# A change to a kernel

A Trainium2 kernel in Tile. Each change is traced through the code before it is run; then its result is given, and at the end why.

## The inputs

From the reference program:

~~~python
D_MODEL = 2048
BATCH = 1
SEQ = 256
DEPTH = 1
MIX_WIDTH = D_MODEL
ATTN_WIDTH = MIX_WIDTH // 2
CONV_WIDTH = MIX_WIDTH - ATTN_WIDTH
HEAD_DIM = 128
N_HEADS = ATTN_WIDTH // HEAD_DIM
CONV_GROUP = 128
N_CONV_GROUPS = CONV_WIDTH // CONV_GROUP
CONV_K = 3
IN_WIDTH = 3 * ATTN_WIDTH + 3 * CONV_WIDTH
MOBA_BLOCK = 256
MOBA_TOPK = 3
Q_CHUNK = 32
D_FF = 5632
FFN_CONV_K = 3
EPS = 1e-6
NEG_INF = -1e30
kernel_name = "hybrid_moba_shortconv_convffn_block"
_drawn_inputs = setup_inputs
def setup_inputs(seed: int = 0) -> dict:
    key = jax.random.key(seed)
    ks = jax.random.split(key, 20)
    f32 = jnp.float32
    nrm = lambda k, shape, s: jax.random.normal(k, shape, f32) * s
    gain = lambda k, shape: 1.0 + 0.02 * jax.random.normal(k, shape, f32)
    return {
        "x": jax.random.normal(ks[0], (BATCH, SEQ, D_MODEL), f32),
        "c": jax.random.normal(ks[1], (BATCH, D_MODEL), f32),
        "w_ada": nrm(ks[2], (DEPTH, D_MODEL, 6 * D_MODEL), 0.5 * D_MODEL ** -0.5),
        "b_ada": nrm(ks[3], (DEPTH, 6 * D_MODEL), 0.02),
        "norm1_g": gain(ks[4], (DEPTH, D_MODEL)),
        "w_in": nrm(ks[5], (DEPTH, D_MODEL, IN_WIDTH), D_MODEL ** -0.5),
        "q_norm_g": gain(ks[6], (DEPTH, HEAD_DIM)),
        "k_norm_g": gain(ks[7], (DEPTH, HEAD_DIM)),
        "conv_w": nrm(ks[8], (DEPTH, CONV_K, CONV_WIDTH), CONV_K ** -0.5),
        "conv_b": nrm(ks[9], (DEPTH, CONV_WIDTH), 0.02),
        "attn_out_g": gain(ks[10], (DEPTH, ATTN_WIDTH)),
        "conv_out_g": gain(ks[11], (DEPTH, CONV_WIDTH)),
        "w_out": nrm(ks[12], (DEPTH, MIX_WIDTH, D_MODEL), MIX_WIDTH ** -0.5),
        "norm2_g": gain(ks[13], (DEPTH, D_MODEL)),
        "w_ffn_up": nrm(ks[14], (DEPTH, D_MODEL, 2 * D_FF), D_MODEL ** -0.5),
        "ffn_conv_w": nrm(ks[15], (DEPTH, FFN_CONV_K, 2 * D_FF), FFN_CONV_K ** -0.5),
        "ffn_conv_b": nrm(ks[16], (DEPTH, 2 * D_FF), 0.02),
        "w_ffn_down": nrm(ks[17], (DEPTH, D_FF, D_MODEL), D_FF ** -0.5),
    }
def setup_inputs(seed=0):
    import zlib
    import numpy as np
    out = dict(_drawn_inputs(seed))
    spreads = {}
    factors = {'norm1_g': 7.366,
     'q_norm_g': 8.0,
     'k_norm_g': 8.0,
     'conv_b': 8.0,
     'attn_out_g': 8.0,
     'conv_out_g': 8.0,
     'norm2_g': 8.0,
     'ffn_conv_b': 8.0}
    for name, (base, spread) in spreads.items():
        noise = np.random.default_rng([zlib.crc32(name.encode()), seed]).standard_normal(out[name].shape)
        drawn = base * np.exp(spread * noise) if base else spread * noise
        out[name] = __import__('jax').numpy.asarray(drawn.astype(out[name].dtype))
    for name, factor in factors.items():
        out[name] = (out[name] * factor).astype(out[name].dtype)
    return out
~~~

## The kernel

This version passes the check below. Parts that the changes do not touch are left out, as marked.

~~~python
from contextlib import ExitStack
import concourse.bass as bass
import concourse.tile as tile
from concourse import mybir
from concourse.masks import make_identity
from concourse._compat import with_exitstack
F32 = mybir.dt.float32
F32R = mybir.dt.float32r
AF = mybir.ActivationFunctionType
ALU = mybir.AluOpType
AX = mybir.AxisListType
P = 128
D = 2048
S = 256
NK = D // P
ATT = 1024
HD = 128
NH = 8
DFF = 5632
EPS = 1e-6
SCALE = HD ** -0.5
NEG = -1e30
SH1, SC1, G1, SH2, SC2, G2 = range(6)
CFG = {'plan': [['a', 0, 6], ['b', 0, 6],
          ['x', [6, 7, 8, 9, 10, 11, 12, 13, 14, 15, 16, 17, 18, 19, 20, 21],
           [[0, 1, 2, 3], [4, 5, 6, 7], [8, 9, 10, 11]], [[0, 'A'], [1, 'A'], [0, 'B'], [1, 'B']],
           [[0, 1, 2, 3], [0, 1, 2, 3], [1, 3], [1, 3], [1, 3], [1, 3], [0, 0, 1, 1, 2, 2, 3, 3], [1, 3], [1, 3],
            [1, 3], [1, 3], [0, 0, 1, 1, 2, 2, 3, 3], [1, 3], [1, 3], [1, 3], [1, 3]]]],
 'last': 14,
 'gate_rows': [4, 5, 13, 16, 19, 29, 30, 35, 40, 44, 57, 61, 67, 76, 80, 82],
 'unit_act': [0, 1, 2, 3, 4, 5, 6, 7],
 'join': [[9, 13], [16, 20]],
 'ada': [[0, 2, 256, False, 0, 5], [2, 0, 2048, False, 26, 22], [5, 0, 2048, False, 40, 32],
         [0, 8, 512, True, 11, 12], [3, 8, 512, False, 55, 7], [4, 0, 1024, False, 23, 22], [0, 4, 512, True, 4, 6],
         [0, 12, 512, False, 17, 4], [1, 4, 512, False, 3, 7], [4, 12, 512, False, 67, 8], [1, 8, 1024, False, 9, 8],
         [1, 2, 256, True, 1, 2], [4, 8, 512, False, 64, 8], [3, 0, 1024, False, 46, 10]],
 'bufs': [42, 6, 6, 3, 3],
 'turns': [['c', 0, 2], ['v', 0, 2], ['g', 0, 2], ['x', 0, 2], ['q', 0, 2], ['q', 2, 4], ['c', 2, 4], ['k', 0, 4],
           ['g', 2, 4], ['x', 2, 4], ['x', 4, 8], ['v', 2, 4], ['g1', 4, 8], ['k1', 4, 8], ['v0', 4, 8], ['c', 4, 8],
           ['g0', 4, 8], ['v1', 4, 8], ['q1', 4, 8], ['q0', 4, 16], ['k0', 4, 8], ['k0', 8, 16], ['v0', 8, 16],
           ['q1', 8, 12], ['q1', 12, 16], ['k1', 8, 16], ['v1', 8, 16], ['c0', 8, 16], ['x0', 8, 16], ['g0', 8, 16],
           ['x1', 8, 16], ['c1', 8, 16], ['g1', 8, 16]],
 'fill': [[3, 12]],
 'fill_at': [0, 14, 11],
 'tr3': 0,
 'keep': {},
 'taps': [1, 0, 22],
 'sslag': 1,
 'split': 8,
 'heads': [2, 8, 8, 4, 5, 5, 4, 4],
 'head_steps': [1, 1, 2, 3, 5],
 'conv': [[1, 3, 3, 3, 5, 8, 8, 8], [1, 2, 3, 2, 2, 3, 5, 5]],
 'qk': [[3, 5], [3, 7]],
 'norms': [52, 55],
 'x1': 47,
 'fcols': 14,
 'vload': 17,
 'slag': [[1, 4], [1, 13]],
 'hold': [1, 1, 0],
 'evac': [1, 1, 1],
 'sq': [5, 8, 2],
 'tr': [4, 7, 3],
 'part': 2,
 'up': [0, 0, 1, 3],
 'gate': [15, 16, 23, 21],
 'cls': {'add': 2,
         'h2_rest': 1,
         'att_n': 1,
         'qk_norm': 0,
         'out_norm': 0,
         'cols': -1,
         'conv_q': 0,
         'att_q': -1,
         'up_gate': 2,
         'hold_a': 2,
         'spread': 1,
         'conv_m': 0,
         'ffn_cols': 0,
         'h_chunks': 1,
         'evac_a': 2,
         'evac_down': 0,
         'conv_p': 1,
         'up_conv': 2,
         'att_p': 0,
         'ss_part': 0,
         'up_sum': -1,
         'sq_out': -1,
         'att_s': -1,
         'tr_out': 1,
         'evac': 1,
         'qk_stat': 2,
         'load_x': 1,
         'att_t': 0,
         'att_o': 2,
         'gate_down': -1,
         'conv_g': 2,
         'conv_c': -1,
         'evac_in': 0,
         'qk_root': 0,
         'evac_out': -1,
         'bias': -1,
         'add_bias': -1,
         'up_silu': 2,
         'ss_cols': -1,
         'sum_rows': 1,
         'evac_sum': -1,
         'join_load': 1,
         'join_sum': 2,
         'up_taps': 2,
         'up_adds': 2},
 'up0': [[1, 2, 4], [0, 3, 4], [0, 2, 2], [1, 3, 5], [4, 5, 8], [6, 7, 9]],
 'la': 2,
 'near': 3,
 'h2_wide': 12,
 'direct': 4,
 'spill': [8, 3],
 'back': [-6, 12, 19, 19],
 'x_first': [1, 2, 3, 4, 6, 8, 9, 10, 11, 12, 13, 14, 18, 20, 21, 22, 26, 27, 30, 31, 34, 37, 42, 43, 44, 45, 47, 48,
             49, 50, 51, 53, 56, 60, 61, 62, 65, 66, 67, 69, 74, 80, 82],
 'h_act': True,
 'h_lag': 0,
 'hi_late': [1, 2, 3, 9, 11, 12, 17, 18, 19, 20, 22, 23, 28, 30, 31, 39, 42, 44, 45, 47, 49, 51, 53, 54, 56, 57, 59,
             61, 65, 66, 70, 71, 72, 76, 77, 78, 79, 80, 82, 83, 202, 203, 204, 207, 209, 210, 213, 217, 218, 220,
             222, 223, 224, 225, 226, 228],
 'first_hi': True,
 'cut': [4, 4, 4, 4],
 'fold': 4,
 'twos': [],
 'part_lead': [4, 3, 2],
 'leads': {(8, 'A'): [5, 3, 2],
           (4, 'A'): [5, 4, 3],
           (0, 'B'): [5, 3, 2],
           (20, 's'): [4, 3, 1],
           (12, 'A'): [6, 4, 4],
           (4, 'B'): [4, 3, 3],
           (6, 'B'): [4, 2, 2],
           (3, 'A'): [5, 3, 3],
           (13, 'B'): [3, 1, 1],
           (17, 's'): [3, 3, 3],
           (0, 'A'): [4, 3, 3],
           (5, 'A'): [5, 2, 1],
           (8, 'B'): [5, 4, 2],
           (7, 'A'): [4, 1, 1],
           (7, 'B'): [3, 2, 1],
           (9, 'B'): [4, 2, 1],
           (6, 'A'): [8, 1, 1],
           (11, 'B'): [5, 5, 1],
           (15, 's'): [4, 3, 3],
           (16, 's'): [7, 2, 2],
           (12, 'B'): [2, 1, 1],
           (5, 'B'): [4, 4, 3],
           (2, 'B'): [6, 4, 1],
           (3, 'B'): [4, 3, 3],
           (19, 's'): [4, 3, 1],
           (9, 'A'): [4, 4, 2],
           (10, 'A'): [4, 3, 3],
           (11, 'A'): [5, 4, 1],
           (10, 'B'): [4, 3, 2],
           (1, 'A'): [4, 3, 1],
           (14, 's'): [3, 2, 2],
           (2, 'A'): [4, 2, 1],
           (18, 's'): [5, 4, 2],
           (21, 's'): [4, 4, 2],
           (13, 'A'): [5, 4, 3],
           (1, 'B'): [5, 4, 2]},
 'far': None,
 'sums_lead': 2,
 'sums_first': [108, 170, 192, 104, 114, 205, 107, 198, 174, 206, 141, 166, 148, 184, 165, 92, 227, 185, 91, 140, 157,
                186, 155, 97, 221, 168, 194, 124, 219, 109, 126, 99, 135, 125, 156, 145, 179, 160, 137, 116, 98, 128,
                138, 154, 133, 180, 172, 217, 190, 89, 117, 132, 197, 167, 105, 207, 223, 211, 175, 213],
 'tail': [12, 13],
 'tail_at': [1, 1, 2, 4, 5, 5, 6, 6],
 'conv_taps': [],
 'ups': {21: [0, 0, 1, 1]}}
@with_exitstack
def tile_block(
    ctx: ExitStack,
    tc: tile.TileContext,
    x, c, w_ada, b_ada, norm1_g, w_in, q_norm_g, k_norm_g, conv_w, conv_b,
    attn_out_g, conv_out_g, w_out, norm2_g, w_up, fcw, fcb, w_down, out,
):
    nc = tc.nc
    mm = nc.tensor.matmul
    act = nc.scalar.activation
    V = nc.vector
    const = ctx.enter_context(tc.tile_pool(name="const", bufs=1))
    sb = ctx.enter_context(tc.tile_pool(name="sb", bufs=1))
    ps = ctx.enter_context(tc.tile_pool(name="ps", bufs=1, space=bass.MemoryType.PSUM))
    ctx.enter_context(tc.manual_schedule())
    def bank(name):
        return ps.tile([P, 512], F32, tag="b", bufs=8, name=name)
    N_T2K, N_T1K, N_RAW, N_HL, N_T4K = CFG["bufs"]
    def t2k(name, dt=F32):
        return sb.tile([P, 512], dt, tag="t2k", bufs=N_T2K, name=name)
    def t1k(name, dt=F32):
        return sb.tile([P, 256], dt, tag="t1k", bufs=N_T1K, name=name)
    def small(n, name):
        return sb.tile([P, n], F32, tag="small", bufs=16, name=name, padded_shape=[P, 32])
    def t4k(name, dt=F32):
        return sb.tile([P, 1024], dt, tag="t4k", bufs=N_T4K, name=name)
    def rows(t, srcs, queue):
        at = 0
        for src, r in srcs:
            queue.dma_start(t[at:at + r, :], src)
            at += r
    def by_p(v):
        return v.rearrange("(r p) -> r p", p=P)
    vcb = t1k("vcb")
    vc, vb, nb = vcb[:, :P], vcb[:, P:], 112
    rows(vc, [(by_p(c[0]), 16)], nc.scalar)
    rows(vb[16:], [(by_p(b_ada[0]), 96)], nc.scalar)
    ident = const.tile([P, P], F32, name="ident")
    make_identity(nc, ident)
    ones = const.tile([P, P], F32, name="ones")
    nc.vector.memset(ones, 1.0)
    onesr = const.tile([P, P], F32R, name="onesr")
    V.tensor_copy(onesr, ones)
    mask = const.tile([P, P], F32, name="mask")
    nc.gpsimd.memset(mask, 0.0)
    nc.gpsimd.affine_select(out=mask, in_=mask, compare_op=ALU.is_ge, fill=NEG, base=0,
                            pattern=[[-1, P]], channel_multiplier=1)
    maskb, identb = (const.tile([P, P], mybir.dt.bfloat16, name=n) for n in ("maskb", "identb"))
    V.tensor_copy(maskb, mask)
    V.tensor_copy(identb, ident)
    rows(vb, [(by_p(norm1_g[0]), 16)], nc.gpsimd)
    def to_cols(v, n, name):
        p = bank("pv_" + name)
        nc.tensor.transpose(p[:, :n], v[:n, :], ident[:n, :n])
        t = const.tile([P, n], F32, name=name)
        act(t, p[:, :n], AF.Copy)
        return t
    def rsqrt_a(ss, n, scale):
        m, t = small(n, "rsm"), small(n, "rst")
        V.tensor_scalar(m, ss, scale, EPS, op0=ALU.mult, op1=ALU.add)
        act(t, m, AF.Sqrt)
        return m, t
    def rsqrt_b(r, m, t):
        V.reciprocal(out=r, in_=t)
        V.scalar_tensor_tensor(out=t, in0=r, scalar=-0.5, in1=r, op0=ALU.mult, op1=ALU.mult)
        V.tensor_tensor(out=t, in0=t, in1=m, op=ALU.mult)
        V.scalar_tensor_tensor(out=r, in0=t, scalar=1.5, in1=r, op0=ALU.add, op1=ALU.mult)
    def rsqrt(r, ss, n, scale):
        rsqrt_b(r, *rsqrt_a(ss, n, scale))
    pending, ready = [], []
    def want(issue, key=None):
        pending.append((issue, key))
    def load_next():
        if not pending:
            return
        issue, key = pending.pop(0)
        if isinstance(issue, Ada):
            issue.home()
            return
        t = sb.tile([P, 4, 512], F32, tag="raw", bufs=N_RAW, name="raw")
        issue(t)
        ready.append((key, t))
    def take(key):
        n = [k for k, _ in ready].index(key)
        return ready.pop(n)[1]
    def w_load(w, k0, nk, cols):
        def issue(t):
            if len(cols) == 1:
                a, n = cols[0]
                nc.sync.dma_start(
                    t[:, :nk, :n], w[0, k0 * P:(k0 + nk) * P, a:a + n].rearrange("(k p) f -> p k f", p=P))
            else:
                at = 0
                for a, n in cols:
                    nc.sync.dma_start(
                        t[:, :nk, at:at + n],
                        w[0, k0 * P:(k0 + nk) * P, a:a + n].rearrange("(k p) f -> p k f", p=P))
                    at += n
        return issue
    splits, halfway = [], []
    held = []
    def weight_sums(n):
        t = take(("w", n))
        V.tensor_tensor(out=t[:, 1::2], in0=t[:, 1:3], in1=t[:, 3:4].to_broadcast([P, 2, 512]), op=ALU.add)
        V.tensor_tensor(out=t[:, 2], in0=t[:, 1], in1=t[:, 2], op=ALU.add)
        V.tensor_tensor(out=t[:, 0], in0=t[:, 0], in1=t[:, 2], op=ALU.add)
        held.append(t)
    def split_hi(i, gate=None):
        half = slots[i][1]
        t = held.pop(0) if half == "B" else take(("w", i))
        n = {"A": 3, "B": 4}.get(half, half)
        if gate is not None:
            w = t[:, :n]
            V.tensor_tensor(out=w, in0=w, in1=gB[gate].unsqueeze(1).to_broadcast([P, n, 512]), op=ALU.mult)
        hi = sb.tile([P, 4, 512], F32R, tag="hi", bufs=N_HL, name="hi")
        act(hi[:, :n], t[:, :n], AF.Copy)
        halfway.append((t, hi, n))
    def split_lo():
        t, hi, n = halfway.pop(0)
        lo = sb.tile([P, 4, 512], F32R, tag="lo", bufs=N_HL, name="lo")
        V.tensor_tensor(out=lo[:, :n], in0=t[:, :n], in1=hi[:, :n].bitcast(F32), op=ALU.subtract)
        splits.append((hi, lo))
        load_next()
    csil = const.tile([P, NK], F32, name="csil")
    crep = const.tile([P, NK, 32], F32, name="crep")
    A1 = const.tile([P, NK], F32, name="A1")
    B1 = const.tile([P, NK], F32, name="B1")
    A2 = const.tile([P, NK], F32, name="A2")
    B2 = const.tile([P, NK], F32, name="B2")
    class Ada:
        def __init__(self, part, c0, n, pe):
            self.part, self.c0, self.n, self.pe = part, c0, n, pe
            self.rows = 2048 // n
            self.tiles = NK // self.rows
            self.nch = n // P
            self.acc = None
            self.two = []
            self.used = 0
            self.rows_done = False
        def want(self, r):
            a = self.part * D + self.c0 * P
            k0 = r * self.rows
            def issue(t):
                nc.sync.dma_start(self.view(t), w_ada[0, k0 * P:(k0 + self.rows) * P, a:a + self.n]
                                  .rearrange("(k p) f -> p k f", p=P))
            return issue
        def home(self):
            what = f"ada{self.part}_{self.c0}"
            self.acc = sb.tile([P, 4, 512], F32, tag="raw", bufs=N_RAW, name=what).rearrange("p a b -> p (a b)")
            nc.gpsimd.memset(self.acc, 0.0)
            a = self.part * D + self.c0 * P
            nc.gpsimd.dma_start(self.acc[0:1, :], b_ada[0:1, a:a + self.n])
        def view(self, t):
            return t.rearrange("p a b -> p (a b)").rearrange("p (k f) -> p k f", f=self.n)
# ... lines 329 to 347 left out
        def gate(self):
            return self.part in (G1, G2)
        def evac(self):
            assert self.used == self.tiles
            if self.pe:
                ev = t2k(f"adae{self.part}_{self.c0}")[:, :self.n]
                act(ev, self.acc, AF.Copy)
                self.acc = ev
# ... lines 356 to 368 left out
        def spread(self):
            assert self.rows_done
            i = int(self.part == G2)
            nc.gpsimd.dma_start(self.acc, gsum[i:i + 1, :].to_broadcast([P, D]))
            for f in range(4):
                gB[self.part, f] = self.acc[:, 512 * f:512 * f + 512]
# ... lines 375 to 402 left out
    gsum = nc.dram_tensor("gate_sums", (2, D), F32, kind="Internal").ap()
    gB = {}
    slots, tasks, extra = [], {}, {}
    def at(i, f, *a):
        tasks.setdefault(i, []).append((CFG["cls"].get(f.__name__, 0), f, a))
# ... lines 408 to 412 left out
    QK = ["q0", "k0", "v0", "q1", "k1", "v1"]
    CV = ["c0", "x0", "g0", "c1", "x1", "g1"]
    COL = {"q0": 0, "q1": 1, "k0": 2, "k1": 3, "v0": 4, "v1": 5, "g0": 6, "g1": 7, "c0": 8, "c1": 9,
           "x0": 10, "x1": 11}
    def halves(v):
        return v[:, :256], v[:, 256:]
    def mm_tok(key, hi, lo, kts, nk, first, last, by_t=False, halves=False):
# ... lines 420 to 434 left out
    def evac_in(f):
        if in_last.get(f) == now[0]:
            done.add(f)
        for t in range(2):
            p = mainp[f][t]
            if (f, t) not in pacc:
                pacc[f, t] = t2k(f"pa_{f}{t}")
                act(pacc[f, t], p, AF.Copy)
            else:
                V.tensor_tensor(out=pacc[f, t], in0=p, in1=pacc[f, t], op=ALU.add)
    in_last = {}
    slots_begun = []
    def pair_load(k, f):
        def issue(t):
            n = 1 if not slots_begun else 2
            slots_begun.append(f)
            for j in range(0, 2, n):
                nc.sync.dma_start(t.rearrange("p (k h) f -> p k (h f)", k=2)[:, j:j + n],
                                  w_in[0, (k + j) * P:(k + j + n) * P, COL[f] * 512:COL[f] * 512 + 1024]
                                  .rearrange("(k p) f -> p k f", p=P))
        return issue
# ... lines 456 to 468 left out
        def near(f, d):
            u = uses[f]
            n = u.index(i) + d
            return 0 <= n < len(u) and abs(u[n] - i) <= CFG["keep"].get(f, CFG["near"])
        def go(hi, lo, fs=fs, k=k, new=[not near(f, -1) for f in fs], end=[not near(f, 1) for f in fs]):
            m = 4 // len(fs)
            for h, f in enumerate(fs):
                mm_tok(f, hi[:, h::len(fs)], lo[:, h::len(fs)], [hT[k + j] for j in range(m)], m, new[h], end[h])
        def go_first(hi, lo, fs=fs, end=[not near(f, 1) for f in fs]):
            for f in fs:
                mainp[f] = [bank(f"m{f}{t}") for t in range(2)]
            for low in (False, True):
                for k in range(2):
                    for h, f in enumerate(fs):
                        for v in hT[k][:1 if low else 2]:
                            for t in range(2):
                                mm(mainp[f][t], v[:, t * P:(t + 1) * P], (lo if low else hi)[:, 2 * k + h],
                                   start=k == 0 and not low and v is hT[k][0], stop=low and k == 1 and end[0])
# ... lines 487 to 493 left out
    N_IN = len(slots)
    mixT = {}
    x1, x1T = {}, {}
    ss2 = const.tile([P, 4, 2], F32, name="ss2")
    rAC = {}
    def load_x():
        for t in range(2):
            for f in range(4):
                x1[t, f] = t2k(f"x1_{t}{f}")
                nc.sync.dma_start(x1[t, f], x[0, t * P:(t + 1) * P, f * 512:(f + 1) * 512])
    def evac_a(f):
        done.add("ea")
        for t in range(2):
            y = t2k(f"y{f}{t}")
            V.scalar_tensor_tensor(out=y, in0=mainp["A", f][t], scalar=rAC["A"][:, t:t + 1], in1=gB[G1, f],
                                   op0=ALU.mult, op1=ALU.mult)
            V.tensor_tensor(out=x1[t, f], in0=y, in1=x1[t, f], op=ALU.add)
    ya = {}
    def hold_a(f):
        assert ("A", f) in done
        for t in range(2):
            ya[t, f] = t2k(f"y{f}{t}")
            act(ya[t, f], mainp["A", f][t], AF.Copy, scale=rAC["A"][:, t:t + 1])
    def evac_out(f):
        assert ("C", f) in done
        done.add(f"ev{f}")
        for t in range(2):
            y = ya[t, f]
            V.scalar_tensor_tensor(out=y, in0=mainp["C", f][t], scalar=rAC["C"][:, t:t + 1], in1=y,
                                   op0=ALU.mult, op1=ALU.add)
            V.tensor_tensor(out=y, in0=y, in1=gB[G1, f], op=ALU.mult)
            V.tensor_tensor(out=x1[t, f], in0=y, in1=x1[t, f], op=ALU.add)
    def sq_out(f):
        assert f"ev{f}" in done
        done.add(f"sq{f}")
        for t in range(2):
            act(t2k("x1s"), x1[t, f], AF.Square, accum_out=ss2[:, f, t:t + 1])
    def rows_of(t, f):
        return out[0, t * P:(t + 1) * P, f * 512:(f + 1) * 512]
    def spill(f):
        assert f"sq{f}" in done and f"tr{f}" in done
        for t in range(2):
            nc.scalar.dma_start(rows_of(t, f), x1.pop((t, f)))
    def unspill(f):
        for t in range(2):
            x1[t, f] = t2k(f"x1_{t}{f}")
            nc.sync.dma_start(x1[t, f], rows_of(t, f))
    def tr_out(f):
        assert f"ev{f}" in done
        done.add(f"tr{f}")
        for h in range(2):
            p = bank(f"x1t{f}{h}")
            for k in range(2):
                for t in range(2):
                    nc.tensor.transpose(p[:, k * 256 + t * P:k * 256 + (t + 1) * P],
                                        x1[t, f][:, (2 * h + k) * P:(2 * h + k + 1) * P], ident)
            x1T[f * 2 + h] = t2k(f"x1T{f}{h}")
            act(x1T[f * 2 + h], p, AF.Copy)
    def ss_part():
        assert {"sq0", "sq1", "sq2"} <= done
        done.add("part")
        V.tensor_reduce(out=ss2[:, 3], in_=ss2[:, :3].rearrange("p f t -> p t f"), axis=AX.X, op=ALU.add)
        V.tensor_scalar(ss2[:, 3], ss2[:, 3], 1.0 / D, EPS, op0=ALU.mult, op1=ALU.add)
        act(small(2, "pre"), ss2[:, 3], AF.Sqrt)
# ... lines 558 to 560 left out
        def go(hi, lo, part=part, f=f, k=k, tf=n == len(seq) - 1):
            mm_tok((part, f), hi, lo, [mixT[k + j] for j in range(4)], 4, k % 8 == 0, k % 8 == 4, tf, (part, f) == ("C", 3))
            if k % 8 == 4:
                done.add((part, f))
# ... lines 565 to 575 left out
    N_OUT = len(slots)
# ... lines 577 to 584 left out
        def one(t, s, i):
            V.scalar_tensor_tensor(out=y[t][:, s], in0=g[i][:, :s.stop - s.start], scalar=r[:, t:t + 1], in1=gB[G1, f][:, s],
                                   op0=ALU.mult, op1=ALU.mult)
            if i == 2:
                V.scalar_tensor_tensor(out=ss2[:, 3, 1:2], in0=q[:, 1:2], scalar=1.0 / D, in1=ss2[:, 3, 1:2],
                                       op0=ALU.mult, op1=ALU.add)
            V.tensor_tensor(out=x1[t, f][:, s], in0=y[t][:, s], in1=x1[t, f][:, s], op=ALU.add)
            act(t2k("x1s")[:, s], x1[t, f][:, s], AF.Square, accum_out=q[:, i:i + 1])
        def root(t, i):
            V.scalar_tensor_tensor(out=m[:, t:t + 1], in0=q[:, i:i + 1], scalar=1.0 / D, in1=ss2[:, 3, t:t + 1],
                                   op0=ALU.mult, op1=ALU.add)
            act(nrm["t"][:, t:t + 1], m[:, t:t + 1], AF.Sqrt)
# ... lines 597 to 604 left out
    def diag(t):
        r = nrm["r"][:, t:t + 1]
        rsqrt_b(r, nrm["m"][:, t:t + 1], nrm["t"][:, t:t + 1])
        nrm["d", t] = t1k("n2d")[:, :P]
        V.tensor_scalar(nrm["d", t], ident, r, None, op0=ALU.mult)
# ... lines 610 to 624 left out
    def h2_rest(ks):
        h2_chunks(ks, rB[0])
    def h2_chunks(ks, rB):
        assert all((part, c) in done for part in (SC2, SH2) for c in ks)
# ... lines 629 to 661 left out
    def pair(t):
        return t.rearrange("p (k t) -> p k t", k=2)
# ... lines 664 to 713 left out
    def up_taps(grp, w):
        b, y, i = ub[grp][w], t2k(f"uy{grp}"), w * 44 + 2 * grp
        uy.setdefault(grp, []).append(y)
        zs = taps[grp, w] = [t2k("tap") for _ in range(2)]
        for j in range(2):
            s = slice(j * 256, j * 256 + 256)
            act(y[:, s], b[:, s], AF.Identity, bias=fcols[3][:, i + j:i + j + 1], scale=fcols[2][:, i + j:i + j + 1])
            for d in (1, 2):
                act(zs[d - 1][:, s], b[:, s], AF.Copy, scale=fcols[2 - d][:, i + j:i + j + 1])
        if w == 1:
            del ub[grp]
    def up_adds(grp, w):
        y, zs = uy[grp][w], taps.pop((grp, w))
        for d in (1, 2):
            V.tensor_tensor(out=pair(y)[:, :, d:], in0=pair(zs[d - 1])[:, :, :256 - d], in1=pair(y)[:, :, d:], op=ALU.add)
    def up_conv(grp, *ws):
        for w in ws or (0, 1):
            uy.setdefault(grp, []).append(t2k(f"uy{grp}"))
            conv3(ub[grp][w], uy[grp][w], fcols[:3], fcols[3], w * 44 + 2 * grp, 0)
        if not ws or ws[-1] == 1:
            del ub[grp]
    def up_silu(grp):
        act(uy[grp][0], uy[grp][0], AF.Silu)
    gW, gS, gA, gU = {}, {}, {}, {}
    def part_s(grp):
        g, q = gW[grp], t2k(f"gs{grp}")
        gv, qv = (v.rearrange("p (b t) -> p b t", b=4) for v in (g, q))
        V.tensor_tensor(out=qv[:, :2], in0=gv[:, 1:3], in1=gv[:, 3:4].to_broadcast([P, 2, P]), op=ALU.subtract)
        V.tensor_tensor(out=qv[:, 2], in0=gv[:, 2], in1=qv[:, 0], op=ALU.add)
        V.tensor_tensor(out=gv[:, 3], in0=gv[:, 0], in1=qv[:, 2], op=ALU.subtract)
        act(qv[:, 3], gv[:, 1], AF.Copy)
        gS[grp] = q
    rounded = {}
    def part_hi(grp, half):
        g = gS[grp] if half == "B" else gW[grp]
        rounded[grp] = t2k(f"gh{grp}", F32R)
        act(rounded[grp], g, AF.Copy)
    def part_lo(grp, half):
        g = gS.pop(grp) if half == "B" else gW.pop(grp)
        hi, lo = rounded.pop(grp), t2k(f"gl{grp}", F32R)
        V.tensor_tensor(out=lo, in0=g, in1=hi.bitcast(F32), op=ALU.subtract)
        v = [(hi[:, j * P:(j + 1) * P], lo[:, j * P:(j + 1) * P]) for j in range(4)]
        if half == "A":
            gA[grp] = v[0], v[3], v[2]
        elif half == "B":
            gU[grp] = v[3], v[1], v[2], v[0]
        else:
            for j in range(2):
                gT[2 * grp + j] = (hi[:, j * 256:(j + 1) * 256], lo[:, j * 256:(j + 1) * 256])
    def up_gate(grp):
        g, u = uy.pop(grp)
        V.tensor_tensor(out=g, in0=g, in1=u, op=ALU.mult)
        gW[grp] = g
    dacc = {}
    gated = {}
    def fold(f):
        return f >= CFG["fold"]
# ... lines 771 to 784 left out
    def gate_down(f):
        assert (G2, f) in gB
        done.add(f"gd{f}")
        for t in range(2):
            V.tensor_tensor(out=dacc[t, f], in0=dacc[t, f], in1=gB[G2, f], op=ALU.mult)
            V.tensor_tensor(out=x1[t, f], in0=dacc[t, f], in1=x1[t, f], op=ALU.add)
    scr = nc.dram_tensor("down_sums", (2, 8, P, 512), F32, kind="Internal").ap()
    begun, summed = set(), set()
    def evac_sum(seg, cp, j):
        p, y = mainp["U", seg, cp][j], t2k("pu")
        if j in CFG["unit_act"]:
            act(y, p, AF.Copy)
        else:
            V.tensor_copy(y, p)
        if (cp, j) in summed:
            nc.gpsimd.dma_start(scr[cp, j], y, accum_op=ALU.add)
        else:
            nc.gpsimd.dma_start(scr[cp, j], y)
        summed.add((cp, j))
        stored.append(cp)
    joined, stored = {}, []
    def join_load(cp):
        assert stored.count(cp) == 7 * (len(CFG["tail"][:1]) + sum(len(ph[2]) for ph in CFG["plan"] if ph[0] == "x"))
        joined[cp] = [t2k("ju") if (cp, j) in summed else None for j in range(8)]
        for j, y in enumerate(joined[cp]):
            if y is not None:
                nc.sync.dma_start(y, scr[cp, j])
# ... lines 812 to 824 left out
    STD = {(0, 0): 0, (0, 1): 1, (1, 0): 3, (1, 1): 7}
    USE = {"s": (0, 1, 3, 7), "A": (0, 1, 2), "B": (3, 4, 5, 6)}
# ... lines 827 to 843 left out
        def go(hi, lo):
            st = (gU if half == "B" else gA)[grp]
            for low in (False, True):
                for n, j in enumerate(USE[half]):
                    key, (a, b) = (seg, cp, j), st[n]
                    if low:
                        mm(bank_of(key), a, lo[:, n], start=False, stop=j in ends)
                    else:
                        mm(bank_of(key), a, hi[:, n], start=key not in begun, stop=False)
                        begun.add(key)
                        mm(bank_of(key), b, hi[:, n], start=False, stop=False)
        return go
    def bank_of(key):
        seg, cp, j = key
        m = mainp.setdefault(("U", seg, cp), {})
        if j not in m:
            m[j] = bank(f"u{j}")
        return m[j]
    UNITS = {grp for ph in CFG["plan"] if ph[0] == "x" for batch in ph[2] for grp in batch}
    def pair_w(grp, cp, half=None):
        def issue(t):
            if half == "A":
                w = w_down[0, :, cp * 1024:(cp + 1) * 1024]
                nc.sync.dma_start(t[:, :2].rearrange("p a b -> p (a b)"), w[2 * grp * P:(2 * grp + 1) * P])
                nc.sync.dma_start(t[:, 2], w[(2 * grp + 1) * P:(2 * grp + 2) * P, :512])
                return
            nc.sync.dma_start(t.rearrange("p (k h) f -> p k (h f)", k=2),
                              w_down[0, 2 * grp * P:(2 * grp + 2) * P, cp * 1024:(cp + 1) * 1024]
                              .rearrange("(k p) f -> p k f", p=P))
        return issue
    cut = [CFG["split"]]
    UP_SLOTS, LATE = [], set()
# ... lines 876 to 950 left out
                def between(k):
                    for m in range(places[i].count(k)):
                        if todo:
                            half_slot(*todo.pop(0))
# ... lines 955 to 987 left out
        def go(hi, lo, f=f, k=k, n=n):
            last = k + n == kb
            mm_tok(("D", f), hi, lo, [gT[k + j] for j in range(n)], n, k == ka, last, last, f == 3)
# ... lines 991 to 1013 left out
    def h_chunks(ks):
        assert all((part, k) in done for k in ks for part in (SC1, SH1))
        for k in ks[::2]:
            t, hi, lo = t2k("hf"), t2k(f"h{k}", F32R), t2k(f"hl{k}", F32R)
            for j in range(2):
                s = slice(j * 256, (j + 1) * 256)
                act(t[:, s], xnT[k // 2][:, s], AF.Identity, scale=A1[:, k + j:k + j + 1], bias=B1[:, k + j:k + j + 1])
                hT[k + j] = hi[:, s], lo[:, s]
            act(hi, t, AF.Copy)
            V.tensor_tensor(out=lo, in0=t, in1=hi.bitcast(F32), op=ALU.subtract)
# ... lines 1024 to 1048 left out
    ssq = const.tile([P, 32], F32, name="ssq")
    rqk = const.tile([P, 32], F32, name="rqk")
    ssA = const.tile([P, 2], F32, name="ssA")
    def col(which, t, h):
        return (h // 4) * 16 + (0 if which == "q" else 8) + t * 4 + h % 4
    def qk_stat(f):
        which, half = f[0], int(f[1])
        done.add(f + "s")
        assert f in done
        for t in range(2):
            y = t2k("sqj")
            for j in range(4):
                i = col(which, t, 4 * half + j)
                act(y[:, j * P:(j + 1) * P], pacc[f, t][:, j * P:(j + 1) * P], AF.Square,
                    accum_out=ssq[:, i:i + 1])
    def qk_rs(half):
        return ssq[:, 16 * half:16 * half + 16], rqk[:, 16 * half:16 * half + 16]
    rs = {}
    def qk_root(half):
        assert f"q{half}s" in done and f"k{half}s" in done
        rs[half] = rsqrt_a(qk_rs(half)[0], 16, 1.0 / HD)
    def qk_norm(half):
        rsqrt_b(qk_rs(half)[1], *rs[half])
        done.add(f"qk{half}")
        i = col("q", 0, 4 * half)
        V.tensor_scalar(rqk[:, i:i + 8], rqk[:, i:i + 8], SCALE, None, op0=ALU.mult)
        for t in range(2):
            i = col("k", t, 4 * half)
            for j in range(4):
                y = pacc[f"k{half}", t][:, j * HD:(j + 1) * HD]
                act(y, y, AF.Copy, scale=rqk[:, i + j:i + j + 1])
    att = {}
    ssC = const.tile([P, 2], F32, name="ssC")
    def att_t(h):
        assert f"qk{h // 4}" in done
        p = bank(f"at{h}")
        for i, w in enumerate("qk"):
            for t in range(2):
                nc.tensor.transpose(p[:, i * 256 + t * P:i * 256 + (t + 1) * P],
                                    pacc[f"{w}{h // 4}", t][:, (h % 4) * P:(h % 4 + 1) * P], ident)
        qT, kT = t1k("qT"), t1k("kT")
        act(qT, p[:, :256], AF.Copy, scale=gain["q"])
        act(kT, p[:, 256:], AF.Copy, scale=gain["k"])
        att[h] = [qT, kT]
# ... lines 1093 to 1108 left out
    def att_n(h):
        s, z, _ = att[h]
        r = small(2, "r")
        V.reciprocal(out=r, in_=z)
        act(s[:, :128], s[:, :128], AF.Copy, scale=r[:, 0:1])
        act(s[:, 128:], s[:, 128:], AF.Copy, scale=r[:, 1:2])
        att[h] = (s,)
    def att_p(h):
        s, = att[h]
        p = bank(f"ap{h}")
        for j in range(3):
            nc.tensor.transpose(p[:, j * P:(j + 1) * P], s[:, j * P:(j + 1) * P], ident)
        pt = t2k("pt")[:, :384]
        act(pt, p[:, :384], AF.Copy)
        att[h] = pt, None, None, None
# ... lines 1124 to 1145 left out
    def ss_cols(w):
        p = bank("ss" + w)
        n = sums[w].shape[1] // 256
        for t in range(2):
            for j in range(n):
                a = j * 256 + t * P
                mm(p[:, t:t + 1], sums[w][:, a:a + P], ones[:, 0:1], start=j == 0, stop=j == n - 1)
        V.tensor_copy(ssA if w == "A" else ssC, p[:, :2])
        done.add("ss" + w)
    def add_square(w, q, first, last):
        if first:
            sums[w] = q
            return
        V.tensor_tensor(out=sums[w], in0=sums[w], in1=q, op=ALU.add)
        if last:
            if CFG["sslag"]:
                at(now[0] + CFG["sslag"], ss_cols, w)
            else:
                ss_cols(w)
    def att_q(h):
        assert h % 2 and h in mixT and h - 1 in mixT
        done.update((f"ss{h - 1}", f"ss{h}"))
        add_square("A", two[h // 2][1], len([1 for g in range(8) if f"ss{g}" in done]) == 2,
                   all(f"ss{g}" in done for g in range(8)))
    def out_norm(w, s):
        assert "ss" + w in done
        r = const.tile([P, 2], F32, name="r" + w)
        rsqrt(r, s, 2, 1.0 / ATT)
        rAC[w] = r
# ... lines 1175 to 1190 left out
    def conv_p(half):
        assert f"c{half}" in done and f"x{half}" in done
        done.add(f"p{half}")
        for t in range(2):
            a, b = pacc[f"c{half}", t], pacc[f"x{half}", t]
            V.tensor_tensor(out=a, in0=a, in1=b, op=ALU.mult)
    def tr_tok(f, h):
        p = bank(f"tr{f}{h}")
        for k in range(2):
            for t in range(2):
                nc.tensor.transpose(p[:, k * 256 + t * P:k * 256 + (t + 1) * P],
                                    pacc[f, t][:, (2 * h + k) * P:(2 * h + k + 1) * P], ident)
        return p
    def conv_c(half, h):
        assert f"p{half}" in done
        p, c = t2k("cp"), t2k("cv")
        act(p, tr_tok(f"c{half}", h), AF.Copy)
        i = 4 * half + 2 * h
        conv3(p, c, gain["cw"], gain["cb"], i, CFG["taps"][0])
        cv[half, h] = c
    def conv_g(half, h):
        assert f"g{half}" in done
        done.add(f"gm{half}{h}")
        V.tensor_tensor(out=cv[half, h], in0=tr_tok(f"g{half}", h), in1=cv[half, h], op=ALU.mult)
    def conv_m(half, h):
        assert f"gm{half}{h}" in done
        c = cv.pop((half, h))
        hi, lo, y = t2k("mixh", F32R), t2k("mixl", F32R), t2k("my")
        for k in range(2):
            i, s = 4 * half + 2 * h + k, slice(k * 256, (k + 1) * 256)
            act(y[:, s], c[:, s], AF.Copy, scale=gain["C"][:, i:i + 1])
            mixT[8 + i] = hi[:, s], lo[:, s]
        act(hi, y, AF.Copy)
        act(c, c, AF.Square)
        V.tensor_tensor(out=lo, in0=y, in1=hi.bitcast(F32), op=ALU.subtract)
        cq[half, h] = c
    def conv_q(half):
        done.add(f"cq{half}")
        for h in range(2):
            add_square("C", cq.pop((half, h)), half == 0 and h == 0, half == 1 and h == 1)
# ... lines 1231 to 1243 left out
    LA = CFG["la"]
    consume = []
    FAR = CFG["far"]
    def ahead(i):
        a, b = (n + LA + (FAR is not None and n > FAR) for n in (i, i + 1))
        return [n for n in range(a, b) if n < len(slots)]
# ... lines 1250 to 1265 left out
    for t in range(2):
        r = sb.tile([P, 4, 512], F32, tag="hi", bufs=N_HL, name="xr").rearrange("p a b -> p (a b)")
# ... lines 1268 to 1275 left out
    junk = sb.tile([P, 4, 512], F32, tag="lo", bufs=N_HL, name="j1").rearrange("p a b -> p (a b)")
# ... lines 1277 to 1279 left out
    def xn_tr(*js, ts=(0, 1)):
        for t in ts:
            for j in js:
                if j not in xnP:
                    xnP[j] = bank(f"xn{j}")
                for k in range(2):
                    nc.tensor.transpose(xnP[j][:, k * 256 + t * P:k * 256 + (t + 1) * P],
                                        xr[t][:, (2 * j + k) * P:(2 * j + k + 1) * P], ident)
# ... lines 1288 to 1301 left out
    def xn_norm(*js):
        for j in js:
            xnT[j] = t2k(f"xnT{j}")
            V.tensor_tensor(out=xnT[j].rearrange("p (k t) -> p k t", k=2), in0=xnP.pop(j).rearrange("p (k t) -> p k t", k=2),
                            in1=rT.unsqueeze(1).to_broadcast([P, 2, 256]), op=ALU.mult)
# ... lines 1307 to 1318 left out
    hi, lo = (sb.tile([P, 4, 512], F32R, tag=g, bufs=N_HL, name=g) for g in ("hi", "lo"))
# ... lines 1320 to 1345 left out
    def load_v():
        v1, vf = t1k("v1")[:, :P], t2k("vf")
        rows(v1, [(by_p(norm2_g[0]), 16), (conv_w[0].rearrange("k (r p) -> (k r) p", p=P), 24),
                  (by_p(conv_b[0]), 8), (by_p(attn_out_g[0]), 8), (by_p(conv_out_g[0]), 8),
                  (q_norm_g, 1), (k_norm_g, 1)], nc.gpsimd)
        vecs.append(v1)
        for k, src in enumerate((fcw[0, 0], fcw[0, 1], fcw[0, 2], fcb[0])):
            vecs.append(vf[:, k * P:(k + 1) * P])
            rows(vecs[-1], [(by_p(src), 88)], nc.gpsimd)
    fcols, gain = [], {}
    def ffn_cols():
        v1c = to_cols(vecs[0], 66, "v1c")
        gain.update(n2=v1c[:, 0:16], cw=[v1c[:, 16 + 8 * k:24 + 8 * k] for k in range(3)], cb=v1c[:, 40:48],
                    A=v1c[:, 48:56], C=v1c[:, 56:64], q=v1c[:, 64:65], k=v1c[:, 65:66])
        for k, v in enumerate(vecs[1:]):
            fcols.append(to_cols(v, 88, f"fc{k}"))
# ... lines 1362 to 1388 left out
        hi, lo = splits.pop(0)
# ... lines 1390 to 1401 left out
_INS = ['x', 'c', 'w_ada', 'b_ada', 'norm1_g', 'w_in', 'q_norm_g', 'k_norm_g', 'conv_w', 'conv_b',
        'attn_out_g', 'conv_out_g', 'w_out', 'norm2_g', 'w_ffn_up', 'ffn_conv_w', 'ffn_conv_b',
        'w_ffn_down']
_OUTS = [((1, 256, 2048), 'float32')]
def kernel(**inputs):
# ... lines 1407 to 1413 left out
    for name in _INS:
        a = _np.ascontiguousarray(inputs[name])
        arrays[f"in_{name}_dram"] = a
        args.append(nc.dram_tensor(f"in_{name}_dram", a.shape, _mybir.dt.from_np(a.dtype), kind="ExternalInput").ap())
    for i, (shape, dtype) in enumerate(_OUTS):
        dt = _mybir.dt.from_np(_np.dtype(dtype))
        args.append(nc.dram_tensor(f"out_{i}_dram", shape, dt, kind="ExternalOutput").ap())
# ... lines 1421 to 1426 left out
~~~

## The check

Each version is built for the chip and then run in the instruction-level simulator with its race detector on. The run must end, and the outputs must be finite and agree with the reference within bounds. A version can fail by a data race, a semaphore race, a deadlock, NaN or inf, wrong values, a read of memory that it has not written, or a refusal by the build. The simulator fills memory that was never written with NaN and refuses most reads of bytes that still belong to an earlier tile. Tile gives a tile its slot at its first write; tiles of one tag take their slots in the order in which the code first writes them, while other ready work may be reordered; a deadlock over slots is found when the kernel is built. The race detector takes semaphore waits and drains, with what follows from them, as order. Queue order serves between TensorE's matmuls and transposes, except in the row-tile case below; on another engine it does not order a compute instruction's write after an earlier compute instruction's read, whatever the distance. It also counts as data races, when nothing orders them, two engines on one PSUM bank and 32-partition quadrant, reads included; two matmuls from different row tiles of one tiling mode into one bank and quadrant; and two Pool instructions in which different Q7 cores both read or both write the same 16 partitions, the cores being counted from each operand's start partition. A wait on an engine's compute instruction covers its earlier compute instructions. Most reads of SBUF or PSUM bytes last written under another tensor's name are refused, padding included.

## Change 1, to the kernel above

~~~diff
--- before.py
+++ after.py
@@ -34,7 +34,7 @@
          [0, 8, 512, True, 11, 12], [3, 8, 512, False, 55, 7], [4, 0, 1024, False, 23, 22], [0, 4, 512, True, 4, 6],
          [0, 12, 512, False, 17, 4], [1, 4, 512, False, 3, 7], [4, 12, 512, False, 67, 8], [1, 8, 1024, False, 9, 8],
          [1, 2, 256, True, 1, 2], [4, 8, 512, False, 64, 8], [3, 0, 1024, False, 46, 10]],
- 'bufs': [42, 6, 6, 3, 3],
+ 'bufs': [38, 4, 7, 3, 2],
  'turns': [['c', 0, 2], ['v', 0, 2], ['g', 0, 2], ['x', 0, 2], ['q', 0, 2], ['q', 2, 4], ['c', 2, 4], ['k', 0, 4],
            ['g', 2, 4], ['x', 2, 4], ['x', 4, 8], ['v', 2, 4], ['g1', 4, 8], ['k1', 4, 8], ['v0', 4, 8], ['c', 4, 8],
            ['g0', 4, 8], ['v1', 4, 8], ['q1', 4, 8], ['q0', 4, 16], ['k0', 4, 8], ['k0', 8, 16], ['v0', 8, 16],
~~~

### Trace

1. One hunk, one line: `'bufs': [42, 6, 6, 3, 3]` becomes `[38, 4, 7, 3, 2]`, unpacked by `N_T2K, N_T1K, N_RAW, N_HL, N_T4K`. Tag `t2k` loses four slots, `t1k` two, `t4k` one; `raw` gains one; `hi`/`lo` keep three. No index, shape, PSUM bank or semaphore is edited.

2. Space per partition. `t2k` is 512 fp32 = 2048 B, so -8192 B. `t1k` is -2048 B. `raw` is 4×512 fp32, so +8192 B. `t4k` is -4096 B. Net -6144 B. A version that fitted still fits, so refusal for space closes.

3. Data errors. Do fewer slots make a stale read? A slot is handed over only after the earlier tile's accessors, and Tile generates those waits. Values do not depend on slot count. What remains is whether every first write can get a slot in the fixed order of `tc.manual_schedule()`.

4. `raw`, 6 to 7. Users are the weight loads, the `Ada` accumulators made in `home` and `gB`, which keeps `self.acc`. One more slot by itself can only ease that tag.

5. `t1k` with 4. `att_t` writes `qT` and `kT`, two per head. `'heads': [2, 8, 8, 4, 5, 5, 4, 4]` puts pairs of heads at equal offsets, so two heads may hold 4 tiles. `v1` must be dead by then, since `gain["q"]` comes from `ffn_cols`, which reads it. `cls` gives `att_s` -1 and `att_t` 0, so scores go before the next transposes in a slot. If nothing else is live, 4 is exactly enough; the body of `att_s` is left out, so this is tight but not shown to fail.

6. `t4k` with 2: no printed line calls `t4k(`; the users are left out. Nothing can be concluded.

7. `t2k`, input phase. Turns give 48 slots. `evac_in` creates `pacc[f, t]`: 12 names × 2 = 24 tiles, all present after `['k', 0, 4]` (slots 7, 8), because uses more than `near` 3 apart are evacuated. `['q0', 4, 16]` is slots 22 to 24, and `['k0', 4, 8]` at slot 25 still needs chunks 4 to 7. So chunks 4 to 15 live together: 6 pairs × (hi, lo) = 12. Sum 36. `vf` is one more if still awaiting `ffn_cols`. In the last `h_chunks` pair: 24 + 10 + `vf` + `hf` + hi + lo = 38, with `xnT` released after the two `act` calls. Does that exceed 38? No, it reaches it with zero spare, and any `adae` or `sqj` tile held at that point would go over.

8. `t2k`, end of input. `load_x` at `'x1': 47` asks for 8 tiles on the sync queue. Live around it may be the last `hT` (4), mix tiles of finished heads and conv quarters (up to about 12), leftover `pacc` of half 1 (up to 12), squares and `cv` (about 4). With the 8 that approaches 40. If a tile needed to finish attention is first written after `x1_`, the release that `x1_` waits for cannot come. Exact slot offsets are in left-out lines.

9. `t2k`, x phase. If each of the 16 chunks takes one `t2k` tile for its hi/lo, the normalised activations take 16 tiles. `'spill': [8, 3]` probably leaves 2 of `x1`. Batch `[0, 1, 2, 3]` runs `[0,'A'],[1,'A'],[0,'B'],[1,'B']`. `part_hi`/`part_lo` make `gh`, `gl` per group: 8 tiles for A, which cp 1 still needs. `part_s` leaves `gS`, 4 tiles until B. Waiting `gW` of groups 4, 5 and newly gated ones: 2 to 4. Sum 32 to 34.

10. On top, `up_taps`, if it runs, holds `y` plus two `tap` tiles per w; two `uy` and one tap pair would be 4, and `pu` is 1 or more until its DMA. That gives 37 to 39, more where the next group's parts lead (`'leads'` up to 8 slots). This fitted 42; 38 is at or under the demand. The units that would consume `gA` come after these writes in order, so a shortage can be a cycle rather than a delay.

11. Weighing. Races, values and space close by steps 2 and 3. The remaining hazard is slot exhaustion: `t2k` is at 38 of 38 in step 7 and estimated near or over in steps 8 to 10; `t1k` is at 4 of 4. No count is certain, as several lifetimes lie in omitted lines, but several tight places must all hold for a pass. The forecast is that some `t2k` first write waits on a release that follows it, and the build reports a deadlock.

Verdict before the run: it deadlocks (chance of passing: 33 in 100).

### Result

The version passed the check. It also gave the right result on a Trainium2 chip.

## Why change 1 passed

A near version deadlocked:

~~~text
DeadlockException: Deadlock detected!
Tile hl14_1393 (needed by I-1397, InstTensorTensor from kernel.py::1023) is waiting for a slot of tag 't2k' of pool 'sb' (bufs=37); all of that tag's slots are held by h10_1378, h12_1385, h14_1392, h4_819, h6_826, h8_1371, hf_1391, hl10_1379, hl12_1386, hl4_820, hl6_827, hl8_1372, pa_c00_333, pa_c01_335, pa_c10_337, pa_c11_339, pa_g00_448, pa_g01_450, pa_g10_452, pa_g11_454, pa_k00_745, pa_k01_747, pa_k10_749, pa_k11_751, pa_q00_611, pa_q01_613, pa_q10_615, pa_q11_617, pa_v00_386, pa_v01_388, pa_v10_390, pa_v11_392, pa_x00_513, pa_x01_515, pa_x10_517, pa_x11_519, vf_1108.
[cut]
~~~

From that version to this one:

~~~diff
--- before.py
+++ after.py
@@ -35,5 +35,5 @@
          [0, 12, 512, False, 17, 4], [1, 4, 512, False, 3, 7], [4, 12, 512, False, 67, 8], [1, 8, 1024, False, 9, 8],
          [1, 2, 256, True, 1, 2], [4, 8, 512, False, 64, 8], [3, 0, 1024, False, 46, 10]],
- 'bufs': [37, 4, 7, 3, 2],
+ 'bufs': [38, 4, 7, 3, 2],
  'turns': [['c', 0, 2], ['v', 0, 2], ['g', 0, 2], ['x', 0, 2], ['q', 0, 2], ['q', 2, 4], ['c', 2, 4], ['k', 0, 4],
            ['g', 2, 4], ['x', 2, 4], ['x', 4, 8], ['v', 2, 4], ['g1', 4, 8], ['k1', 4, 8], ['v0', 4, 8], ['c', 4, 8],
~~~

The place that could most easily have broken is the last chunk pair that `h_chunks` writes, and there the pool holds exactly enough. The near version's 37 holders are 24 `pa_` tiles, six `h` tiles (`h4` to `h14`), five `hl` tiles (`hl4` to `hl12`), `hf` and `vf`. The waiting tile, `hl14`, is the thirty-eighth.

The wait cannot end at 37. `V.tensor_tensor(out=lo, in0=t, in1=hi.bitcast(F32), op=ALU.subtract)` is both the first write of `hl14` and a reader of `hf` and `h14`, so those two stay held until `hl14` has a slot. Chunks 4 to 13 are still wanted by `['k0', 4, 8], ['k0', 8, 16]` and later turns. The message shows `vf` and all 24 `pa_` tiles still held too.

The first number of `'bufs': [38, 4, 7, 3, 2]` is that missing slot. With it the subtraction can issue, after which `hf` is free for reuse. The two versions differ only in this number, so the pass also shows that no other point needs a thirty-ninth `t2k` slot, and that 4 `t1k` and 2 `t4k` slots suffice. The slot rule comes from Tile's allocation as the check states it; the holders come from the message.

The trace in hindsight. Step 7 reached the deciding count, "24 + 10 + `vf` + `hf` + hi + lo = 38", and the message confirms it tile by tile. The error was the weight given to it: a demand of 38 fits 38 slots. Its possible extra, "any `adae` or `sqj` tile", was not placed in time; neither is among the holders.

Steps 8 to 10 carried the forecast to a deadlock. Step 8 adds upper limits ("up to about 12", "up to 12") that no line shows to coincide. Step 9 has `'spill'` "probably" leaving two tiles. Step 10 then states "37 to 39" and "38 is at or under the demand" as if counted; the pass refutes every value above 38. These were estimates, and step 11 should have kept only the exact count.

Step 5 reads `'heads'` as offsets in pairs of heads, though no printed line says what they count from, and the first two entries are 2 and 8. Steps 1 to 3 hold: the space sum is -6144 B.

To carry over. When a tag's `bufs` is cut, list by name the tiles alive at the tightest first write, including inputs that the writing instruction still reads, and compare that exact count with the new number. A count equal to `bufs` fits, and sums of upper limits from different moments are no evidence of a deadlock.
